# Reordering the per-expert tail of the MoE loop: activation turn moved to the gate bank, token scatter deferred into the next expert's pass

A Trainium2 kernel in raw Bass, reviewed for correctness before it was run.

## The reference

~~~python
import math
import jax, jax.numpy as jnp
from jax import lax
import numpy as np
D_MODEL = 1024
BATCH = 1
SEQ = 256
DEPTH = 1
D_MIX = D_MODEL
ATT_HEADS = 8
HEAD_DIM = 64
D_ATT = ATT_HEADS * HEAD_DIM
CONV_GROUPS = 8
D_CONV = D_MIX - D_ATT
CONV_WIDTH = 31
Q_BLOCK = 128
N_EXPERTS = 32
TOP_K = 4
D_FF = 1024
SWIGLU_LIMIT = 7.0
SWIGLU_ALPHA = 1.702
RMS_EPS = 1e-6
LN_EPS = 1e-5
MASK_VALUE = -1e30
D_IN = 3 * D_ATT + ATT_HEADS + 2 * D_CONV
kernel_name = "hybrid_fox_conformer_moe_layer"
def rmsnorm(x, g):
    xf = x.astype(jnp.float32)
    y = xf * lax.rsqrt(jnp.mean(xf * xf, axis=-1, keepdims=True) + RMS_EPS)
    return (y * g.astype(jnp.float32)).astype(x.dtype)
def layernorm(x, g, b):
    xf = x.astype(jnp.float32)
    mu = jnp.mean(xf, axis=-1, keepdims=True)
    var = jnp.mean(jnp.square(xf - mu), axis=-1, keepdims=True)
    y = (xf - mu) * lax.rsqrt(var + LN_EPS)
    return (y * g.astype(jnp.float32) + b.astype(jnp.float32)).astype(x.dtype)
def forgetting_attention(q, k, v, log_f):
    B, H, T, Dh = q.shape
    scale = 1.0 / math.sqrt(Dh)
    c = lax.cumsum(log_f, axis=2)
    k_pos = jnp.arange(T)
    n_blocks = T // Q_BLOCK
    def one_block(i):
        start = i * Q_BLOCK
        q_blk = lax.dynamic_slice_in_dim(q, start, Q_BLOCK, axis=2)
        c_blk = lax.dynamic_slice_in_dim(c, start, Q_BLOCK, axis=2)
        s = jnp.einsum('bhqd,bhkd->bhqk', q_blk, k).astype(jnp.float32) * scale
        s = s + c_blk[..., :, None] - c[..., None, :]
        q_pos = start + jnp.arange(Q_BLOCK)
        causal = k_pos[None, :] <= q_pos[:, None]
        s = jnp.where(causal, s, MASK_VALUE)
        p = jax.nn.softmax(s, axis=-1).astype(v.dtype)
        return jnp.einsum('bhqk,bhkd->bhqd', p, v)
    o = lax.map(one_block, jnp.arange(n_blocks))
    o = jnp.transpose(o, (1, 0, 3, 2, 4))
    return o.reshape(B, T, H * Dh)
def conformer_conv(glu_in, w_dw, b_dw, ln_g, ln_b):
    a, g = jnp.split(glu_in, 2, axis=-1)
    u = a * jax.nn.sigmoid(g)
    y = lax.conv_general_dilated(
        u, w_dw[:, None, :], window_strides=(1,),
        padding=[(CONV_WIDTH - 1, 0)],
        dimension_numbers=('NWC', 'WIO', 'NWC'),
        feature_group_count=D_CONV) + b_dw
    y = layernorm(y, ln_g, ln_b)
    return jax.nn.silu(y)
def moe_ffn(x, w_router, b_router, w_gu, b_gu, w_down, b_down):
    logits = (x @ w_router + b_router).astype(jnp.float32)
    top_vals, top_idx = lax.top_k(logits, TOP_K)
    top_w = jax.nn.softmax(top_vals, axis=-1)
    gates = jnp.sum(jax.nn.one_hot(top_idx, N_EXPERTS, dtype=jnp.float32)
                    * top_w[..., None], axis=1).astype(x.dtype)
    def expert(acc, params):
        wgu_e, bgu_e, wd_e, bd_e, gate_e = params
        h = x @ wgu_e + bgu_e
        hg, hu = h[:, :D_FF], h[:, D_FF:]
        hg = jnp.minimum(hg, SWIGLU_LIMIT)
        hu = jnp.clip(hu, -SWIGLU_LIMIT, SWIGLU_LIMIT)
        act = (hu + 1.0) * (hg * jax.nn.sigmoid(SWIGLU_ALPHA * hg))
        y = act @ wd_e + bd_e
        return acc + gate_e[:, None] * y, None
    acc0 = jnp.zeros_like(x)
    out, _ = lax.scan(expert, acc0, (w_gu, b_gu, w_down, b_down, gates.T))
    return out
def setup_inputs(seed: int = 0) -> dict:
    key = jax.random.key(seed)
    ks = jax.random.split(key, 20)
    f32 = jnp.float32
    nrm = lambda k, shape, s: jax.random.normal(k, shape, f32) * s
    return {
        "x": nrm(ks[0], (BATCH, SEQ, D_MODEL), 1.0),
        "norm_mix_g": 1.0 + nrm(ks[1], (D_MODEL,), 0.02),
        "w_in": nrm(ks[2], (D_MODEL, D_IN), D_MODEL ** -0.5),
        "b_f": jax.random.uniform(ks[3], (ATT_HEADS,), f32, 1.0, 5.0),
        "b_glu": nrm(ks[4], (2 * D_CONV,), 0.02),
        "w_dw": nrm(ks[5], (CONV_WIDTH, D_CONV), CONV_WIDTH ** -0.5),
        "b_dw": nrm(ks[6], (D_CONV,), 0.02),
        "ln_g": 1.0 + nrm(ks[7], (D_CONV,), 0.02),
        "ln_b": nrm(ks[8], (D_CONV,), 0.02),
        "w_out": nrm(ks[9], (D_MIX, D_MODEL), D_MIX ** -0.5),
        "norm_ffn_g": 1.0 + nrm(ks[10], (D_MODEL,), 0.02),
        "w_router": nrm(ks[11], (D_MODEL, N_EXPERTS), D_MODEL ** -0.5),
        "b_router": nrm(ks[12], (N_EXPERTS,), 0.01),
        "w_gu": nrm(ks[13], (N_EXPERTS, D_MODEL, 2 * D_FF), D_MODEL ** -0.5),
        "b_gu": nrm(ks[14], (N_EXPERTS, 2 * D_FF), 0.02),
        "w_down": nrm(ks[15], (N_EXPERTS, D_FF, D_MODEL), D_FF ** -0.5),
        "b_down": nrm(ks[16], (N_EXPERTS, D_MODEL), 0.02),
        "norm_final_g": 1.0 + nrm(ks[17], (D_MODEL,), 0.02),
    }
def reference(x, norm_mix_g, w_in, b_f, b_glu, w_dw, b_dw, ln_g, ln_b, w_out,
              norm_ffn_g, w_router, b_router, w_gu, b_gu, w_down, b_down,
              norm_final_g):
    B, T, D = x.shape
    h = x
    for _ in range(DEPTH):
        xn = rmsnorm(h, norm_mix_g)
        proj = xn @ w_in
        o0 = 0
        q = proj[..., o0:o0 + D_ATT]; o0 += D_ATT
        k = proj[..., o0:o0 + D_ATT]; o0 += D_ATT
        v = proj[..., o0:o0 + D_ATT]; o0 += D_ATT
        f_logit = proj[..., o0:o0 + ATT_HEADS]; o0 += ATT_HEADS
        glu_in = proj[..., o0:o0 + 2 * D_CONV] + b_glu
        heads = lambda t: jnp.transpose(t.reshape(B, T, ATT_HEADS, HEAD_DIM), (0, 2, 1, 3))
        log_f = jax.nn.log_sigmoid((f_logit + b_f).astype(jnp.float32))
        log_f = jnp.transpose(log_f, (0, 2, 1))
        att_o = forgetting_attention(heads(q), heads(k), heads(v), log_f)
        conv_o = conformer_conv(glu_in, w_dw, b_dw, ln_g, ln_b)
        mixed = jnp.concatenate([att_o, conv_o], axis=-1)
        h = h + mixed @ w_out
        hn = rmsnorm(h, norm_ffn_g).reshape(B * T, D)
        h = h + moe_ffn(hn, w_router, b_router, w_gu, b_gu, w_down, b_down).reshape(B, T, D)
    return rmsnorm(h, norm_final_g)
_drawn_inputs = setup_inputs
def setup_inputs(seed=0):
    import zlib
    import numpy as np
    out = dict(_drawn_inputs(seed))
    spreads = {}
    factors = {'b_gu': 5.555, 'b_down': 6.379, 'norm_final_g': 2.869}
    for name, (base, spread) in spreads.items():
        noise = np.random.default_rng([zlib.crc32(name.encode()), seed]).standard_normal(out[name].shape)
        drawn = base * np.exp(spread * noise) if base else spread * noise
        out[name] = __import__('jax').numpy.asarray(drawn.astype(out[name].dtype))
    for name, factor in factors.items():
        out[name] = (out[name] * factor).astype(out[name].dtype)
    return out
~~~

## The kernel before

This version passed the check below.

Parts that the change does not touch are left out, as marked.

~~~python
from contextlib import ExitStack
import concourse.bass as bass
import numpy as np
from concourse import mybir
F32 = mybir.dt.float32
BF16 = mybir.dt.bfloat16
I32 = mybir.dt.int32
U32 = mybir.dt.uint32
ALU = mybir.AluOpType
ACT = mybir.ActivationFunctionType
AX = mybir.AxisListType
P = 128
TOP_K = 4
Q_BLOCK = 128
SWIGLU_LIMIT = 7.0
SWIGLU_ALPHA = 1.702
RMS_EPS = 1e-6
LN_EPS = 1e-5
MASK_VALUE = -1e30
SLOTS = 21
SLOT = 2048
CAP = 64
def hybrid_layer(nc, x, norm_mix_g, w_in, b_f, b_glu, w_dw, b_dw, ln_g, ln_b, w_out, norm_ffn_g,
                 w_router, b_router, w_gu, b_gu, w_down, b_down, norm_final_g, out):
    _, SEQ, D = x.shape
    HEADS = b_f.shape[0]
    D_CONV = b_dw.shape[0]
    D_ATT = D - D_CONV
    DH = D_ATT // HEADS
    TAPS = w_dw.shape[0]
    E = w_router.shape[1]
    D_FF = w_down.shape[1]
    TB = SEQ // P
    KB = D // P
    CB = D_CONV // P
    FB = D_FF // P
    HALF = D // 2
    PAD = TAPS - 1
    SCALE = float(DH) ** -0.5
    assert SEQ == 2 * P == 2 * Q_BLOCK and D == D_FF == 1024 and D_ATT == D_CONV == HALF == 512
    assert DH == 64 and SEQ % CAP == 0 and E <= P
    PIECES = ["glu_a", "glu_g", "q", "k", "v", "out_conv", "out_att"]
    PIECE_COLS = {"q": 0, "k": D_ATT, "v": 2 * D_ATT,
                  "glu_a": 3 * D_ATT + HEADS, "glu_g": 3 * D_ATT + HEADS + D_CONV}
    F_COL = 3 * D_ATT
    FIRST_PIECE = SLOTS - 1 - 2 * len(PIECES)
    UP_CHUNKS, DOWN_CHUNKS = KB, FB // 2
    CHUNKS = UP_CHUNKS + DOWN_CHUNKS
    assert FIRST_PIECE == 6
    UNROLL = next(u for u in range(1, E + 1) if u * CHUNKS % SLOTS == 0)
    LOOP_FROM = E % UNROLL
    LOOPS = E // UNROLL
    ROUNDS = UNROLL * CHUNKS // SLOTS
    def slot_of(e, i):
        return (CHUNKS * e + i) % SLOTS
    def uses_of(e, i):
        s = slot_of(e, i)
        piece_before = FIRST_PIECE <= s < SLOTS - 1 and (s - FIRST_PIECE) % 2 == 0
        return int(piece_before) + (CHUNKS * e + i) // SLOTS + 1
    GROUPS = [(0, [0, 1, 2, 3]), (0, [4, 5, 6, 7])] + [(1, [h, h + 1]) for h in range(0, HEADS, 2)]
    with ExitStack() as ctx:
        def sb(name, shape, dt):
            return ctx.enter_context(nc.sbuf_tensor(name, shape, dt))
        def sem(name):
            return ctx.enter_context(nc.semaphore(name))
        ring = sb("ring", [P, (SLOTS - 1) * SLOT], F32)
        region_q = sb("region_q", [P, 2048], F32)
        region_k = sb("region_k", [P, 2048], F32)
        region_x = sb("region_x", [P, 2048], F32)
        region_m = sb("region_m", [P, 4224], F32)
        CONV_Y, T1_PARTS = 2176, 1536
        x_sb = region_q[:, :].rearrange("p (t d) -> p t d", t=TB)
        q_aug = region_q[:, :].rearrange("p (h t) -> p h t", h=HEADS)
        hn = region_q[:, :].rearrange("p (t d) -> p t d", t=TB)
        gate_h, sig_h, up_h = (region_q[:, 512 * n:512 * (n + 1)] for n in range(3))
        result = hn
        xn = region_k[:, :].rearrange("p (t d) -> p t d", t=TB)
# ... lines 78 to 82 left out
        tok_t = region_x[:, 0:512].rearrange("p (k c) -> p k c", k=KB)
        act_t_flat, y_sb, scatter_flat = (region_x[:, 512 * n:512 * (n + 1)] for n in (1, 2, 3))
        act_t = act_t_flat.rearrange("p (j n) -> p j n", j=4)
        scatter_sb = scatter_flat.rearrange("p (j n) -> p j n", j=4)
        bdown_sb = region_x[:, 512:1536]
        v_sb = region_m[:, 0:1024].rearrange("p (s n) -> p s n", s=TB)
# ... lines 89 to 96 left out
        ROWS_SLOT, DECAY_SLOT, BGU_SLOT = 3, 4, 5
# ... lines 98 to 102 left out
        X_SLOT = FIRST_PIECE + 2 * PIECES.index("q")
        x_again = ring[:, X_SLOT * SLOT:(X_SLOT + 1) * SLOT].rearrange("p (t d) -> p t d", t=TB)
        bgu_parts = sb("bgu_parts", [96, 2, 1024], BF16)
        bias_sel = sb("bias_sel", [96, E // 2, P], BF16)
        ident = sb("ident", [P, P], F32)
        ident_b = sb("ident_b", [P, P], BF16)
        causal = sb("causal", [P, P], BF16)
# ... lines 110 to 116 left out
        G_MIX, B_A, B_G, B_DW, LN_G, LN_B, G_FFN = 0, 8, 12, 16, 20, 24, 28
# ... lines 118 to 144 left out
        resid = ctx.enter_context(nc.psum_tensor("resid", [P, TB, D], F32))
        work = ctx.enter_context(nc.psum_tensor("work", [P, 4, 512], F32))
        GATE_BANK, UP_BANK, TURN_BANK, OUT_BANK = range(4)
        S_BANKS, T_BANK, O_BANK = (1, 2), 3, 0
# ... lines 149 to 176 left out
        BANK_OF = {n: (n - 1) % 4 for n in range(1, 10)} | {10: 1, 11: 3}
        MEAN_BANK = VAR_BANK = 0
        HT_BANKS = ((1, 2), (0, 1))
        LOGITS_BANK, CHOICE_BANK = 3, 2
# ... lines 181 to 210 left out
        def _(sp):
# ... lines 212 to 218 left out
            for name in PIECES:
# ... lines 220 to 227 left out
                if name == "glu_g":
                    src = b_gu.rearrange("(e g) (u h n) -> g u e h n", g=2, u=2, h=2)
                    for part in range(3):
                        for g in range(2):
                            for u in range(2):
                                c = (2 * g + u) * HALF
                                sp.dma_start(bgu_raw[32 * part:32 * part + 32, c:c + HALF], src[g, u]).then_inc(bgu_in, 16)
            released = {"glu_a": (proj_done, 5), "glu_g": (proj_done, 5), "q": (proj_done, 7), "k": (proj_done, 9),
                        "v": (proj_done, 11), "out_conv": (conv_added, 1), "out_att": (h_done, 3)}
# ... lines 237 to 267 left out
        def _(pool):
            nc.gpsimd.memset(ident[:, :], 0.0).then_inc(ident_step, 1)
            pool.wait_ge(ident_step, 1)
            nc.gpsimd.affine_select(out=ident[:, :], in_=ident[:, :], compare_op=ALU.not_equal, fill=1.0,
# ... lines 272 to 336 left out
        def _(act):
# ... lines 338 to 348 left out
            act.wait_ge(vecs_turned, 1)
            nc.scalar.activation(cols[:, :], work[:, 3, 0:36], ACT.Copy).then_inc(cols_ready, 1)
            nc.scalar.activation(dw_cols[:, :, :], work[:, 3, 64:64 + 32 * CB].rearrange("p (c j) -> p c j", c=CB)[:, :, 0:TAPS],
                                 ACT.Copy).then_inc(cols_ready, 1)
            act.dma_start(wr_sb[:, :, :], w_router.rearrange("(k p) n -> p k n", p=P)).then_inc(router_in, 16)
            act.dma_start(br_row[:, :], b_router.partition_broadcast(P)).then_inc(router_in, 16)
# ... lines 355 to 364 left out
            for c in range(CB):
# ... lines 366 to 371 left out
                nc.scalar.activation(conv_y[:, c, :], u_pad[:, c, 0:SEQ], ACT.Identity, scale=dw_cols[:, c, 0:1],
                                     bias=cols[:, B_DW + c:B_DW + c + 1]).then_inc(taps_started, 1)
                nc.scalar.activation(conv_odd[:, c, :], u_pad[:, c, 1:1 + SEQ], ACT.Copy, scale=dw_cols[:, c, 1:2]).then_inc(taps_started, 1)
                if c == 1:
                    act.wait_ge(bgu_in, 16 * 12)
                    nc.scalar.activation(flat[0:96, :], bgu_raw[0:96, :], ACT.Copy).then_inc(bgu_cast, 1)
            act.wait_ge(decay_ready, 2)
            act.wait_ge(aug_zeroed, 4)
            act.dma_start(q_aug[DH:DH + 1, :, :], fg[:, 2, :]).then_inc(decay_in, 16)
            act.dma_start(k_aug[DH + 1:DH + 2, :, :], fg[:, 3, :]).then_inc(decay_in, 16)
            for rows, rests in ((slice(32, 64), 1), (slice(64, 96), 2)):
                act.wait_ge(bgu_rest, rests)
                nc.scalar.activation(flat[rows, :], bgu_raw[rows, :], ACT.Copy).then_inc(bgu_cast, 1)
            def split_heads(n):
                dst, first = (q_aug if n < 8 else k_aug), 4 * (n % 2)
                act.wait_ge(proj_done, n)
                for odd in range(2):
                    h = first + odd
                    done = nc.scalar.activation(
                        dst[0:DH, h:h + 3:2, :],
                        work[DH * odd:DH * odd + DH, BANK_OF[n], :].rearrange("p (c t) -> p c t", c=2), ACT.Copy)
                done.then_inc(proj_copied, 1)
            split_heads(6)
            act.wait_ge(bgu_rest, 3)
            nc.scalar.activation(flat[64:96, :], bgu_raw[64:96, :], ACT.Copy).then_inc(bgu_cast, 1)
            split_heads(7)
            act.dma_start(x_again, x[0, :, :].rearrange("(t p) d -> p t d", p=P)).then_inc(x_again_in, 16)
            split_heads(8)
            split_heads(9)
            def copy_values(n):
                act.wait_ge(proj_done, n)
                nc.scalar.activation(v_sb[:, n - 10, :], work[:, BANK_OF[n], :], ACT.Copy).then_inc(proj_copied, 1)
            copy_values(10)
            act.wait_ge(centred, 1)
# ... lines 406 to 418 left out
            def copy_output(qb):
                act.wait_ge(att_done, 2 if qb == 0 else len(GROUPS))
                nc.scalar.activation(att_y[:, :, qb * P:(qb + 1) * P], work[:, O_BANK, :].rearrange("p (k t) -> p k t", k=4),
                                     ACT.Copy).then_inc(att_copied, 1)
            exps(0)
            act.wait_ge(var_ready, 1)
# ... lines 425 to 437 left out
            def square_h(t):
                if t == 0:
                    act.wait_ge(h_copied, 1)
                    act.wait_ge(conv_ready, 1)
                else:
                    act.wait_ge(h1_copied, 2)
                mean_square(hn[:, t, :], region_m[:, 1024:2048] if t == 0 else region_m[:, T1_PARTS:T1_PARTS + 1024],
                            stat[:, 8 + t:9 + t], h_squared)
            def root_h(t):
                act.wait_ge(h_mean, t + 1)
                nc.scalar.activation(stat[:, 12 + t:13 + t], stat[:, 10 + t:11 + t], ACT.Sqrt).then_inc(h_root, 1)
            def copy_h1(half):
                act.wait_ge(h_done, 2 + half)
                nc.scalar.activation(hn[:, 1, half * HALF:(half + 1) * HALF], resid[:, 1, half * HALF:(half + 1) * HALF],
                                     ACT.Copy).then_inc(h1_copied, 1)
            def cast_part(t, n):
                if n == 0:
                    act.wait_ge(h_scale, t + 1)
                    nc.scalar.activation(hn_parts[t][:, 0, :], resid[:, t, :], ACT.Copy, scale=stat[:, 14 + t:15 + t]).then_inc(part_act, 1)
                else:
                    act.wait_ge(part_dve, t + 1)
                    nc.scalar.activation(hn_parts[t][:, 1, :], hn[:, t, :], ACT.Copy).then_inc(part_act, 1)
            def copy_logits(t):
                act.wait_ge(logits_done, t + 1)
                nc.scalar.activation(logits_t[:, t * P:(t + 1) * P], work[0:E, 3, t * P:(t + 1) * P], ACT.Copy)\
                    .then_inc(logits_t_ready, 1)
            square_h(0)
# ... lines 465 to 469 left out
            copy_h1(0)
            copy_logits(0)
            cast_part(0, 1)
            copy_h1(1)
            square_h(1)
            root_h(1)
            cast_part(1, 0)
            copy_logits(1)
            cast_part(1, 1)
            act.dma_start(final_gain, norm_final_g.partition_broadcast(P)).then_inc(final_gain_in, 16)
            act.wait_ge(top_diff, 1)
            nc.scalar.activation(top_w[:, 1, :, :], top_w[:, 0, :, :], ACT.Exp).then_inc(top_exp, 1)
            act.wait_ge(gates_turned, 1)
            act.wait_ge(moe_zeroed, 2)
            nc.scalar.activation(gates_t[0:E, :], work[0:E, TURN_BANK, 0:SEQ], ACT.Copy).then_inc(gates_t_ready, 1)
            def expert_pass(n):
                act.wait_ge(gate_clamped, n + 1)
                nc.scalar.activation(sig_h, gate_h, ACT.Sigmoid, scale=SWIGLU_ALPHA).then_inc(sig_ready, 1)
                act.wait_ge(weighted_turned, n + 1)
                nc.scalar.activation(scatter_flat, work[:, TURN_BANK, :], ACT.Copy).then_inc(scatter_ready, 1)
                act.wait_ge(act_turned, n + 1)
                nc.scalar.activation(act_t_flat, work[:, TURN_BANK, :], ACT.Copy).then_inc(act_t_ready, 1)
                act.wait_ge(slots_used, n * CHUNKS + CHUNKS)
                nc.scalar.activation(y_sb, work[:, OUT_BANK, :], ACT.Copy).then_inc(y_ready, 1)
            experts(act, lambda e, k, turn: expert_pass(e))
            total = extras(act, lambda e, r, o: expert_pass(o + E))
            nc.scalar.activation(stat[:, 15:16], stat[:, 14:15], ACT.Sqrt).then_inc(o_root, 1)
            for t in range(TB):
                act.wait_ge(scattered, total * (TB * (SEQ // CAP - 1)) + (TB * (E - 1) + t + 1))
                mean_square(resid[:, t, :], work[:, GATE_BANK:UP_BANK + 1, :].rearrange("p b n -> p (b n)"), stat[:, t:t + 1], o_squared)
                act.wait_ge(o_mean, t + 1)
                nc.scalar.activation(stat[:, 4 + t:5 + t], stat[:, 2 + t:3 + t], ACT.Sqrt).then_inc(o_root, 1)
        @block.vector
        def _(dve):
            V = nc.vector
            def inv_rms(n, src, mid, into, squared_sem, mean_sem, root_sem, scale_sem, roots_before=0):
                dve.wait_ge(squared_sem, n + 1)
                V.tensor_scalar(mid[0], src, 1.0 / D, RMS_EPS, ALU.mult, ALU.add).then_inc(mean_sem, 1)
                dve.wait_ge(root_sem, n + 1 + roots_before)
                V.reciprocal(into, mid[1]).then_inc(scale_sem, 1)
                dve.wait_ge(scale_sem, n + 1)
            for t in range(TB):
                inv_rms(t, stat[:, t:t + 1], (stat[:, 2 + t:3 + t], stat[:, 4 + t:5 + t]), stat[:, 6 + t:7 + t],
                        x_squared, x_mean, x_root, x_scale)
                V.tensor_scalar(xn[:, t, :], x_sb[:, t, :], stat[:, 6 + t:7 + t], None, ALU.mult).then_inc(xn_ready, 1)
            dve.wait_ge(cols_ready, 1)
            for n in range(4):
# ... lines 517 to 523 left out
            dve.wait_ge(decay_exp, 1)
            V.tensor_scalar(fg[:, 3, :], fg[:, 2, :], 1.0, None, ALU.add).then_inc(fg_step, 1)
            dve.wait_ge(decay_exp, 2)
            V.scalar_tensor_tensor(fg[:, 5, :], fg[:, 0, :], 0.0, fg[:, 4, :], ALU.min, ALU.subtract).then_inc(fg_step, 1)
# ... lines 528 to 530 left out
            dve.wait_ge(fg_step, 5)
            V.tensor_scalar(fg[:, 2, :], fg[:, 4, :], 1.0 / SCALE, None, ALU.mult).then_inc(decay_ready, 1)
            V.tensor_scalar(fg[:, 3, :], fg[:, 4, :], -1.0 / SCALE, None, ALU.mult).then_inc(decay_ready, 1)
            FIRST = 2
            OPS = TAPS - FIRST + 1
            with dve.Fori(0, CB) as c:
                dve.wait_ge(taps_started, FIRST * c + FIRST)
                for j in range(FIRST, TAPS):
                    acc = (conv_y if j % 2 == 0 else conv_odd)[:, c, :]
                    if j >= FIRST + 2:
                        dve.wait_ge(tap_done, c * OPS + (j - FIRST - 1))
# ... lines 542 to 548 left out
            def row_max(g):
# ... lines 550 to 554 left out
                dve.wait_ge(max_step, g + 1)
                V.tensor_scalar(amax[:, g, 0:len(heads)], amax[:, g, 0:len(heads)], -SCALE, None, ALU.mult)\
                    .then_inc(max_ready, 1)
            def normalise(g):
# ... lines 559 to 574 left out
            dve.wait_ge(var_done, 1)
            V.tensor_scalar(ln_s[:, 0, :], work[:, VAR_BANK, 0:SEQ], LN_EPS, None, ALU.add).then_inc(var_ready, 1)
            normalise(0)
            dve.wait_ge(root_ready, 1)
# ... lines 579 to 604 left out
            dve.wait_ge(count_ready, 3)
            then(V.tensor_scalar(expert_no[:, :], count[:, 0:E], -1.0, None, ALU.add))
            dve.wait_ge(router_in, 32)
            def copy_h_turned(t, g):
# ... lines 609 to 615 left out
            def less_first_part(t):
                dve.wait_ge(part_act, 2 * t + 1)
                V.scalar_tensor_tensor(hn[:, t, :], resid[:, t, :], stat[:, 14 + t:15 + t], hn_parts[t][:, 0, :],
                                       ALU.mult, ALU.subtract).then_inc(part_dve, 1)
            def choose(t):
# ... lines 621 to 630 left out
            dve.wait_ge(h_done, 1)
            V.tensor_copy(hn[:, 0, :], resid[:, 0, :]).then_inc(h_copied, 1)
            copy_h_turned(0, 0)
            copy_h_turned(0, 1)
            scale_h(0)
            less_first_part(0)
            copy_h_turned(1, 0)
            choose(0)
            copy_h_turned(1, 1)
            scale_h(1)
            less_first_part(1)
            choose(1)
            dve.wait_ge(places_done, 1)
            V.tensor_tensor(place[:, :, 0:E], work[:, TURN_BANK, 0:TB * E].rearrange("p (t e) -> p t e", t=TB), chosen[:, :, :],
                            ALU.mult).then_inc(place_ready, 1)
            dve.wait_ge(place_ready, 1)
            def select_tokens(e, r, g):
                dve.wait_ge(gathered, g)
                for t in range(TB):
                    done = V.tensor_scalar(select[:, t, :], count[:, bass.ds(r * CAP, CAP)], place[:, t, bass.ds(e, 1)], None,
                                           ALU.is_equal)
                done.then_inc(select_ready, 1)
            def weigh_tokens(e, r, g):
                dve.wait_ge(gathered, g + 1)
                for t in range(TB):
                    done = V.tensor_scalar(weighted[:, t, CAP:2 * CAP], count[:, bass.ds(r * CAP, CAP)],
                                           place[:, t, bass.ds(e, 1)], gates[:, t, bass.ds(e, 1)], ALU.is_equal, ALU.mult)
                done.then_inc(weighted_ready, 1)
            def expert_pass(n):
                dve.wait_ge(slots_used, n * CHUNKS + UP_CHUNKS)
                V.tensor_scalar(gate_h, work[:, GATE_BANK, :], SWIGLU_LIMIT, None, ALU.min).then_inc(gate_clamped, 1)
                V.tensor_scalar(up_h, work[:, UP_BANK, :], SWIGLU_LIMIT, -SWIGLU_LIMIT, ALU.min, ALU.max).then_inc(up_clamped, 1)
                dve.wait_ge(gate_clamped, n + 1)
                dve.wait_ge(sig_ready, n + 1)
                V.tensor_tensor(sig_h, sig_h, gate_h, ALU.mult).then_inc(glu_ready, 1)
                dve.wait_ge(glu_ready, n + 1)
                dve.wait_ge(up_clamped, n + 1)
                V.scalar_tensor_tensor(up_h, up_h, 1.0, sig_h, ALU.add, ALU.mult).then_inc(act_ready, 1)
            def copy_tokens(g):
                dve.wait_ge(gathered, g + 1)
                V.tensor_tensor(tok_t, work[:, OUT_BANK, :].rearrange("p (k c) -> p k c", k=KB),
                                cols[:, G_FFN:G_FFN + KB].unsqueeze(2).to_broadcast([P, KB, CAP]), ALU.mult).then_inc(tok_t_ready, 1)
# ... lines 673 to 677 left out
            then(V.reduce_sum(top_s[:, 0, :], top_w[:, 1, :, :], AX.X))
            then(V.reciprocal(top_s[:, 1, :], top_s[:, 0, :]))
            then(V.tensor_tensor(top_w[:, 2, :, :], top_w[:, 1, :, :], top_s[:, 1, :].unsqueeze(2).to_broadcast([P, TB, TOP_K]),
                                 ALU.mult))
            for t in range(TB):
                then(V.tensor_tensor(onehot[:, 1, t, :, :], onehot[:, 0, t, :, :],
                                     top_w[:, 2, t, :].unsqueeze(2).to_broadcast([P, TOP_K, E]), ALU.mult))
            V.tensor_reduce(gates[:, :, :], onehot[:, 1, :, :, :].rearrange("p t k e -> p t e k"), AX.X, ALU.add)\
                .then_inc(gates_ready, 1)
            dve.wait_ge(gates_ready, 1)
            then(V.tensor_scalar(over_f[:, 0, :], work[0:1, TURN_BANK, TB * E:TB * E + E], float(CAP), None, ALU.is_gt))
            then(V.memset(over_f[:, 3, :], 1.0))
            then(V.tensor_tensor_scan(over_f[:, 1, :], over_f[:, 3, :], over_f[:, 0, :], 0.0, ALU.mult, ALU.add))
            then(V.tensor_tensor(over_f[:, 2, :], over_f[:, 1, :], over_f[:, 0, :], ALU.subtract))
            then(V.tensor_copy(over[:, 0, :], over_f[:, 0, :]))
            then(V.tensor_copy(over[:, 1, :], over_f[:, 2, :]))
            V.tensor_copy(over_all[:, :], over_f[:, 1, E - 1:E]).then_inc(over_ready, 1)
            def expert(e, k, turn):
                weigh_tokens(e, 0, e)
                select_tokens(e + 1, 0, e + 1)
                expert_pass(e)
                copy_tokens(e + 1)
            experts(dve, expert)
            def extra(e, r, o):
                select_tokens(e, r, o + (E + 1))
                copy_tokens(o + (E + 1))
                weigh_tokens(e, r, o + (E + 1))
                expert_pass(o + E)
            extras(dve, extra)
            dve.wait_ge(final_gain_in, 16)
            for t in range(TB):
                inv_rms(t, stat[:, t:t + 1], (stat[:, 2 + t:3 + t], stat[:, 4 + t:5 + t]), stat[:, 6 + t:7 + t],
                        o_squared, o_mean, o_root, o_scale, roots_before=1)
                V.scalar_tensor_tensor(result[:, t, :], resid[:, t, :], stat[:, 6 + t:7 + t], final_gain,
                                       ALU.mult, ALU.mult).then_inc(result_ready, 1)
        @block.tensor
        def _(pe):
            def mm(out_, lhsT, rhs, start, stop):
                return nc.tensor.matmul(out_, lhsT, rhs, start=start, stop=stop, skip_group_check=True)
            def keep_warm(n, out_):
                for _ in range(n):
                    mm(out_, ident[:, :], ident[:, :], True, True)
            pe.wait_ge(ident_ready, 1)
            keep_warm(10, resid[:, 0, 0:P])
            def turn_normed(n):
                t, g = n // 2, n % 2
                pe.wait_ge(xn_ready, t + 1)
                for j in range(4):
                    last = nc.tensor.transpose(work[:, n, j * P:(j + 1) * P], xn[:, t, (4 * g + j) * P:(4 * g + j + 1) * P], ident[:, :])
                last.then_inc(xn_turned, 1)
            turn_normed(0)
            turn_normed(1)
            pe.wait_ge(vecs_in, 16 * 6)
            nc.tensor.transpose(work[:, 3, 0:36], vec_rows, ident[0:36, 0:36])
            pe.wait_ge(dw_in, 16)
            for c in range(CB):
                last = nc.tensor.transpose(work[:, 3, 64 + 32 * c:64 + 32 * c + TAPS], dw_rows[:, c * P:(c + 1) * P],
                                           ident[0:TAPS, 0:TAPS])
            last.then_inc(vecs_turned, 1)
            turn_normed(2)
# ... lines 738 to 741 left out
            def columns(bank, at, name, c):
                for kb in range(KB):
                    last = mm(work[:, bank, at:at + SEQ], piece(name)[:, kb, c * P:(c + 1) * P], xn_t[:, kb, :], kb == 0, kb == KB - 1)
                return last
            keep_warm(4, resid[:, 0, 0:P])
            pe.wait_ge(xnt_ready, 4)
            pe.wait_ge(wf_in, 16)
            for kb in range(KB):
                last = mm(work[0:HEADS, 0, 0:SEQ], wf_sb[:, kb, :], xn_t[:, kb, :], kb == 0, kb == KB - 1)
            last.then_inc(proj_done, 1)
            arrived("glu_a")
# ... lines 753 to 761 left out
            for n in range(6, 10):
                name = "q" if n < 8 else "k"
                if n % 2 == 0:
                    arrived(name)
# ... lines 766 to 769 left out
            def values(n):
                for kb in range(KB):
                    last = mm(work[:, BANK_OF[n], :], xn_t[:, kb, (n - 10) * P:(n - 9) * P], piece("v")[:, kb, :], kb == 0, kb == KB - 1)
                last.then_inc(proj_done, 1)
            arrived("v")
# ... lines 775 to 777 left out
            for t in range(TB):
                for h in range(2):
                    last = mm(resid[:, t, h * HALF:(h + 1) * HALF], ident[:, :], x_again[:, t, h * HALF:(h + 1) * HALF], True, False)
            last.then_inc(x_added, 1)
            pe.wait_ge(consts_ready, 5)
            pe.wait_ge(proj_copied, 9)
            pe.wait_ge(tap_done, CB * (TAPS - 1))
            for c in range(CB):
                last = mm(work[:, MEAN_BANK, 0:SEQ], mean_w[:, :], conv_y[:, c, :], c == 0, c == CB - 1)
            last.then_inc(mean_done, 1)
            def scores(g):
# ... lines 789 to 793 left out
                for n, h in enumerate(heads):
                    mm(work[:, bank, n * w:n * w + keys], q_aug[:, h, qb * P:(qb + 1) * P], k_aug[:, h, 0:keys], True, False)
                    last = mm(work[:, bank, n * w + qb * P:n * w + keys], ident_b[:, :], causal[:, :], False, True)
                last.then_inc(scores_done, 1)
            def turn(g):
                pe.wait_ge(probs_ready, g + 1)
                if g >= 1:
                    pe.wait_ge(probs_t_ready, g)
                else:
                    pe.wait_ge(proj_copied, 11)
                for b in range(4):
                    last = nc.tensor.transpose(work[:, T_BANK, b * P:(b + 1) * P], probs(g)[:, b * P:(b + 1) * P], ident[:, :])
                last.then_inc(probs_turned, 1)
            def weigh_values(g):
# ... lines 808 to 812 left out
                for h in heads:
                    to = work[DH * (h % 2):DH * (h % 2) + DH, O_BANK, (h // 2) * P:(h // 2 + 1) * P]
                    for s in range(qb + 1):
                        last = mm(to, v_sb[:, s, h * DH:(h + 1) * DH], probs_t[:, g % 2, b * P:(b + 1) * P], s == 0, s == qb)
                        b += 1
                last.then_inc(att_done, 1)
# ... lines 819 to 829 left out
            for c in range(CB):
                last = mm(work[:, VAR_BANK, 0:SEQ], mean_w[:, :], ln_tmp[:, c, :], c == 0, c == CB - 1)
            last.then_inc(var_done, 1)
            values(11)
# ... lines 834 to 870 left out
            def turn_h(t, g):
                if t == 0:
                    pe.wait_ge(h_copied, 1)
                    pe.wait_ge(exp_done, len(GROUPS))
                else:
                    pe.wait_ge(h1_copied, g + 1)
                    if g > 0:
                        pe.wait_ge(ht_ready, 1)
                for j in range(4):
                    last = nc.tensor.transpose(work[:, HT_BANKS[t][g], j * P:(j + 1) * P], hn[:, t, (4 * g + j) * P:(4 * g + j + 1) * P],
                                               ident[:, :])
                last.then_inc(h_turned, 1)
            def route(t, blocks):
                for kb in blocks:
                    last = mm(work[0:E, LOGITS_BANK, t * P:(t + 1) * P], wr_sb[:, kb, :], h_t[:, kb, t * P:(t + 1) * P],
                              kb == 0, kb == KB - 1)
                return last
            def turn_logits(t):
                pe.wait_ge(logits_t_ready, t + 1)
                if t > 0:
                    pe.wait_ge(chosen_ready, t)
                nc.tensor.transpose(work[:, CHOICE_BANK, t * E:(t + 1) * E], logits_t[:, t * P:(t + 1) * P], ident[0:E, 0:E])\
                    .then_inc(logits_turned, 1)
            turn_h(0, 0)
# ... lines 895 to 910 left out
            turn_logits(1)
            keep_warm(12, work[:, GATE_BANK, 0:P])
            pe.wait_ge(chosen_ready, TB)
            for t in range(TB):
                for s in range(t + 1):
                    mm(work[:, TURN_BANK, t * E:(t + 1) * E], (upto if s == t else ones_b)[:, :], chosen_b[:, s, :], s == 0, s == t)
            for s in range(TB):
                last = mm(work[0:1, TURN_BANK, TB * E:TB * E + E], ones_b[:, 0:1], chosen_b[:, s, :], s == 0, s == TB - 1)
            last.then_inc(places_done, 1)
            def gather(g):
                pe.wait_ge(select_ready, g + 1)
                for kb in range(KB):
                    for n in range(3 * TB):
                        last = mm(work[:, OUT_BANK, kb * CAP:(kb + 1) * CAP], hn_parts[n // 3][:, n % 3, kb * P:(kb + 1) * P],
                                  select[:, n // 3, :], n == 0, n == 3 * TB - 1)
                last.then_inc(gathered, 1)
            def turn_gates():
                pe.wait_ge(gates_ready, 1)
                pe.wait_ge(over_ready, 1)
                for t in range(TB):
                    last = nc.tensor.transpose(work[0:E, TURN_BANK, t * P:(t + 1) * P], gates[:, t, :], ident[:, :])
                last.then_inc(gates_turned, 1)
            def add_bdown():
                pe.wait_ge(bdown_in, 16)
                for t in range(TB):
                    for h in range(2):
                        mm(resid[:, t, h * HALF:(h + 1) * HALF], gates_t[:, t * P:(t + 1) * P], bdown_sb[:, h * HALF:(h + 1) * HALF], False, False)
            def slot_arrived(k, i, turn):
                pe.wait_ge(slot_full[slot_of(k, i)], turn * (16 * ROUNDS) + 16 * uses_of(k, i))
            def expert_pass(e, n, g, next_g, arrived_chunk, slot, is_first=False):
                for bank in (GATE_BANK, UP_BANK):
                    mm(work[:, bank, :], bias_sel[:, e // 2, :], bgu_parts[:, e % 2, bank * 512:(bank + 1) * 512], True, False)
                pe.wait_ge(tok_t_ready, g + 1)
                for kb in range(KB):
                    if is_first and kb == KB // 2:
                        turn_gates()
                    arrived_chunk(kb)
                    w = chunk(slot(kb))
                    for bank in (GATE_BANK, UP_BANK):
                        for h in range(2):
                            c = bank * D_FF + h * HALF
                            last = mm(work[CAP * h:CAP * (h + 1), bank, :], tok_t[:, kb, :], w[:, c:c + HALF], False, kb == KB - 1)
                    last.then_inc(slots_used, 1)
                if is_first:
                    pe.wait_ge(gates_t_ready, 1)
                pe.wait_ge(weighted_ready, n + 1)
                for h in range(2):
                    for t in range(TB):
                        last = nc.tensor.transpose(work[:, TURN_BANK, (h * TB + t) * P:(h * TB + t + 1) * P],
                                                   weighted[:, t, (1 - h) * CAP:(1 - h) * CAP + P], ident[:, :])
                last.then_inc(weighted_turned, 1)
                if next_g is not None:
                    gather(next_g)
                if is_first:
                    add_bdown()
                pe.wait_ge(act_ready, n + 1)
                pe.wait_ge(scatter_ready, n + 1)
                for j in range(4):
                    last = nc.tensor.transpose(work[:, TURN_BANK, j * P:(j + 1) * P], up_h[:, j * P:(j + 1) * P], ident[:, :])
                last.then_inc(act_turned, 1)
                pe.wait_ge(act_t_ready, n + 1)
                if next_g is not None:
                    pe.wait_ge(tok_t_ready, next_g + 1)
                for m in range(DOWN_CHUNKS):
                    arrived_chunk(UP_CHUNKS + m)
                    w = chunk(slot(UP_CHUNKS + m))
                    for b in range(2):
                        f = 2 * m + b
                        lhsT = act_t[:, f % 4, (f // 4) * CAP:(f // 4 + 1) * CAP]
                        for h in range(2):
                            last = mm(work[CAP * h:CAP * (h + 1), OUT_BANK, :], lhsT, w[:, b * D + h * HALF:b * D + (h + 1) * HALF],
                                      f == 0, f == FB - 1)
                    last.then_inc(slots_used, 1)
                pe.wait_ge(y_ready, n + 1)
                for t in range(TB):
                    for h in range(2):
                        last = mm(resid[:, t, h * HALF:(h + 1) * HALF], scatter_sb[:, h * TB + t, :], y_sb, False, False)
                    last.then_inc(scattered, 1)
            keep_warm(6, work[:, GATE_BANK, 0:P])
            pe.wait_ge(part_pool, TB)
            gather(0)
            pe.wait_ge(bias_sel_ready, 3)
            pe.wait_ge(bgu_cast, 4)
            experts(pe, lambda e, k, turn: expert_pass(e, e, e, e + 1, lambda i: slot_arrived(k, i, turn), lambda i: slot_of(k, i),
                                                       is_first=(k == 0 and LOOP_FROM > 0)))
            def extra(e, r, o):
                gather(o + (E + 1))
                expert_pass(e, o + E, o + (E + 1), None,
                            lambda i: pe.wait_ge(slot_full[slot_of(E, i)], o * 16 + 16 * uses_of(E, i)), lambda i: slot_of(E, i))
            extras(pe, extra)
_INS = ["x", "norm_mix_g", "w_in", "b_f", "b_glu", "w_dw", "b_dw", "ln_g", "ln_b", "w_out", "norm_ffn_g",
        "w_router", "b_router", "w_gu", "b_gu", "w_down", "b_down", "norm_final_g"]
def kernel(**inputs):
    import concourse.bacc as bacc
    from concourse.bass_utils import run_bass_kernel_spmd
    nc = bacc.Bacc("TRN2", target_bir_lowering=False, num_devices=1, dynamic_dma_scratch_size=1024)
    arrays, args = {}, []
    for name in _INS:
        a = np.ascontiguousarray(inputs[name])
        arrays[f"in_{name}"] = a
        args.append(nc.dram_tensor(f"in_{name}", a.shape, mybir.dt.from_np(a.dtype), kind="ExternalInput").ap())
    result = nc.dram_tensor("result", inputs["x"].shape, F32, kind="ExternalOutput").ap()
    hybrid_layer(nc, *args, result)
    return run_bass_kernel_spmd(nc, [arrays], core_ids=[0]).results[0]["result"]
~~~

## The change

The change takes PE stalls out of each expert pass by no longer waiting for that expert's own `y_ready` before moving on. The scatter of expert n-1 into `resid` now runs inside expert n's pass, one token block on each side of the activation transposes. Those transposes move to `GATE_BANK`, which is free once the clamps have read it, so they no longer queue behind the weighted-selection transposes in `TURN_BANK`. The scalar engine's copies are reordered to match, and `weigh_tokens` is keyed to `weighted_turned`, the actual last reader of `weighted`.

~~~diff
--- before.py
+++ after.py
@@ -49,8 +49,9 @@
     assert FIRST_PIECE == 6
     UNROLL = next(u for u in range(1, E + 1) if u * CHUNKS % SLOTS == 0)
     LOOP_FROM = E % UNROLL
     LOOPS = E // UNROLL
+    assert LOOP_FROM > 0
     ROUNDS = UNROLL * CHUNKS // SLOTS
     def slot_of(e, i):
         return (CHUNKS * e + i) % SLOTS
     def uses_of(e, i):
@@ -484,12 +485,12 @@
             nc.scalar.activation(gates_t[0:E, :], work[0:E, TURN_BANK, 0:SEQ], ACT.Copy).then_inc(gates_t_ready, 1)
             def expert_pass(n):
                 act.wait_ge(gate_clamped, n + 1)
                 nc.scalar.activation(sig_h, gate_h, ACT.Sigmoid, scale=SWIGLU_ALPHA).then_inc(sig_ready, 1)
+                act.wait_ge(act_turned, n + 1)
+                nc.scalar.activation(act_t_flat, work[:, GATE_BANK, :], ACT.Copy).then_inc(act_t_ready, 1)
                 act.wait_ge(weighted_turned, n + 1)
                 nc.scalar.activation(scatter_flat, work[:, TURN_BANK, :], ACT.Copy).then_inc(scatter_ready, 1)
-                act.wait_ge(act_turned, n + 1)
-                nc.scalar.activation(act_t_flat, work[:, TURN_BANK, :], ACT.Copy).then_inc(act_t_ready, 1)
                 act.wait_ge(slots_used, n * CHUNKS + CHUNKS)
                 nc.scalar.activation(y_sb, work[:, OUT_BANK, :], ACT.Copy).then_inc(y_ready, 1)
             experts(act, lambda e, k, turn: expert_pass(e))
             total = extras(act, lambda e, r, o: expert_pass(o + E))
@@ -649,10 +650,11 @@
                 for t in range(TB):
                     done = V.tensor_scalar(select[:, t, :], count[:, bass.ds(r * CAP, CAP)], place[:, t, bass.ds(e, 1)], None,
                                            ALU.is_equal)
                 done.then_inc(select_ready, 1)
-            def weigh_tokens(e, r, g):
-                dve.wait_ge(gathered, g + 1)
+            def weigh_tokens(e, r, n, is_first=False):
+                if not is_first:
+                    dve.wait_ge(weighted_turned, n)
                 for t in range(TB):
                     done = V.tensor_scalar(weighted[:, t, CAP:2 * CAP], count[:, bass.ds(r * CAP, CAP)],
                                            place[:, t, bass.ds(e, 1)], gates[:, t, bass.ds(e, 1)], ALU.is_equal, ALU.mult)
                 done.then_inc(weighted_ready, 1)
@@ -692,17 +694,17 @@
             then(V.tensor_copy(over[:, 0, :], over_f[:, 0, :]))
             then(V.tensor_copy(over[:, 1, :], over_f[:, 2, :]))
             V.tensor_copy(over_all[:, :], over_f[:, 1, E - 1:E]).then_inc(over_ready, 1)
             def expert(e, k, turn):
-                weigh_tokens(e, 0, e)
+                weigh_tokens(e, 0, e, is_first=(k == 0))
                 select_tokens(e + 1, 0, e + 1)
                 expert_pass(e)
                 copy_tokens(e + 1)
             experts(dve, expert)
             def extra(e, r, o):
                 select_tokens(e, r, o + (E + 1))
                 copy_tokens(o + (E + 1))
-                weigh_tokens(e, r, o + (E + 1))
+                weigh_tokens(e, r, o + E)
                 expert_pass(o + E)
             extras(dve, extra)
             dve.wait_ge(final_gain_in, 16)
             for t in range(TB):
@@ -934,8 +936,15 @@
                 pe.wait_ge(bdown_in, 16)
                 for t in range(TB):
                     for h in range(2):
                         mm(resid[:, t, h * HALF:(h + 1) * HALF], gates_t[:, t * P:(t + 1) * P], bdown_sb[:, h * HALF:(h + 1) * HALF], False, False)
+            def scatter(n, t):
+                if t == 0:
+                    pe.wait_ge(scatter_ready, n + 1)
+                    pe.wait_ge(y_ready, n + 1)
+                for h in range(2):
+                    last = mm(resid[:, t, h * HALF:(h + 1) * HALF], scatter_sb[:, h * TB + t, :], y_sb, False, False)
+                last.then_inc(scattered, 1)
             def slot_arrived(k, i, turn):
                 pe.wait_ge(slot_full[slot_of(k, i)], turn * (16 * ROUNDS) + 16 * uses_of(k, i))
             def expert_pass(e, n, g, next_g, arrived_chunk, slot, is_first=False):
                 for bank in (GATE_BANK, UP_BANK):
@@ -950,25 +959,32 @@
                         for h in range(2):
                             c = bank * D_FF + h * HALF
                             last = mm(work[CAP * h:CAP * (h + 1), bank, :], tok_t[:, kb, :], w[:, c:c + HALF], False, kb == KB - 1)
                     last.then_inc(slots_used, 1)
+                if next_g is not None:
+                    if not is_first:
+                        pe.wait_ge(y_ready, n)
+                    gather(next_g)
+                if is_first:
+                    add_bdown()
+                elif next_g is not None:
+                    scatter(n - 1, 0)
+                pe.wait_ge(act_ready, n + 1)
+                for j in range(4):
+                    last = nc.tensor.transpose(work[:, GATE_BANK, j * P:(j + 1) * P], up_h[:, j * P:(j + 1) * P], ident[:, :])
+                last.then_inc(act_turned, 1)
+                if next_g is not None and not is_first:
+                    scatter(n - 1, 1)
                 if is_first:
                     pe.wait_ge(gates_t_ready, 1)
+                else:
+                    pe.wait_ge(scatter_ready, n)
                 pe.wait_ge(weighted_ready, n + 1)
                 for h in range(2):
                     for t in range(TB):
                         last = nc.tensor.transpose(work[:, TURN_BANK, (h * TB + t) * P:(h * TB + t + 1) * P],
                                                    weighted[:, t, (1 - h) * CAP:(1 - h) * CAP + P], ident[:, :])
                 last.then_inc(weighted_turned, 1)
-                if next_g is not None:
-                    gather(next_g)
-                if is_first:
-                    add_bdown()
-                pe.wait_ge(act_ready, n + 1)
-                pe.wait_ge(scatter_ready, n + 1)
-                for j in range(4):
-                    last = nc.tensor.transpose(work[:, TURN_BANK, j * P:(j + 1) * P], up_h[:, j * P:(j + 1) * P], ident[:, :])
-                last.then_inc(act_turned, 1)
                 pe.wait_ge(act_t_ready, n + 1)
                 if next_g is not None:
                     pe.wait_ge(tok_t_ready, next_g + 1)
                 for m in range(DOWN_CHUNKS):
@@ -980,24 +996,23 @@
                         for h in range(2):
                             last = mm(work[CAP * h:CAP * (h + 1), OUT_BANK, :], lhsT, w[:, b * D + h * HALF:b * D + (h + 1) * HALF],
                                       f == 0, f == FB - 1)
                     last.then_inc(slots_used, 1)
-                pe.wait_ge(y_ready, n + 1)
-                for t in range(TB):
-                    for h in range(2):
-                        last = mm(resid[:, t, h * HALF:(h + 1) * HALF], scatter_sb[:, h * TB + t, :], y_sb, False, False)
-                    last.then_inc(scattered, 1)
             keep_warm(6, work[:, GATE_BANK, 0:P])
             pe.wait_ge(part_pool, TB)
             gather(0)
             pe.wait_ge(bias_sel_ready, 3)
             pe.wait_ge(bgu_cast, 4)
             experts(pe, lambda e, k, turn: expert_pass(e, e, e, e + 1, lambda i: slot_arrived(k, i, turn), lambda i: slot_of(k, i),
-                                                       is_first=(k == 0 and LOOP_FROM > 0)))
+                                                       is_first=(k == 0)))
+            for t in range(TB):
+                scatter(E - 1, t)
             def extra(e, r, o):
                 gather(o + (E + 1))
                 expert_pass(e, o + E, o + (E + 1), None,
                             lambda i: pe.wait_ge(slot_full[slot_of(E, i)], o * 16 + 16 * uses_of(E, i)), lambda i: slot_of(E, i))
+                for t in range(TB):
+                    scatter(o + E, t)
             extras(pe, extra)
 _INS = ["x", "norm_mix_g", "w_in", "b_f", "b_glu", "w_dw", "b_dw", "ln_g", "ln_b", "w_out", "norm_ffn_g",
         "w_router", "b_router", "w_gu", "b_gu", "w_down", "b_down", "norm_final_g"]
 def kernel(**inputs):
~~~

## The check

The check is the build for the chip, then a run in the instruction-level simulator with its race detector on. The run must end, and the outputs must be finite and agree with the reference within bounds. The ways it can end:

A. it passes
B. a data race: two accesses to the same memory (SBUF, PSUM or DRAM) that nothing orders, a PSUM bank conflict among them
C. a semaphore race: a wait that different increments can meet, or an increment or clear that is not ordered with a wait and can change what the wait sees
D. deadlock or hang: instructions wait on each other for ever, whether the build finds the cycle, the simulator stops, or the run times out
E. NaN or inf turns up in an output or on the way
F. wrong values: finite, but they differ from the reference by more than the check allows
G. a read of memory that was never written or still holds another tile's data, or an access out of bounds
H. the build refuses the kernel: no space, an operand or instruction that the hardware rules do not allow, or a check of the builder such as low-precision accumulation
I. the chip stops the program with an error

## The review, before the run

With the asserted sizes and E = 32: CHUNKS = 12, UNROLL = 7, LOOP_FROM = 4, LOOPS = 4. Pass 0 is therefore peeled, and `is_first=(k == 0)` names it alone.

**`gates_t` in pass 0 (least trust).** ACT writes it: `nc.scalar.activation(gates_t[0:E, :], ...).then_inc(gates_t_ready, 1)`. PE reads it as lhsT in `add_bdown`, whose only wait is `pe.wait_ge(bdown_in, 16)`. Before the change, `pe.wait_ge(gates_t_ready, 1)` came ahead of the weighted transposes and so ahead of `add_bdown`. Now `add_bdown()` follows the up-projection and `gather(1)` directly, while the `gates_t_ready` wait comes later, after the activation transposes, where it protects only `TURN_BANK`.

A transitive order could replace it, so each PE wait of pass 0 before `add_bdown` was followed back:
- `tok_t_ready` 1 comes from DVE `copy_tokens`, which needs `gathered` 1.
- `gates_ready` and `over_ready` in `turn_gates` come from DVE and precede the ACT copy.
- `select_ready` 2 comes from `select_tokens(1)`, which needs only `gathered` 1.
- `slot_full` and `bdown_in` are DMA arrivals. Their issue code is partly hidden, but the ACT lines after the `gates_t` copy are visible and issue no DMA there. Nothing suggests another engine holds the b_down load for `gates_t_ready`.

The first ACT-derived order that reaches the copy is `act_ready` 1 (`gates_t` copy, sigmoid, `sig_ready`, DVE, `act_ready`). PE waits for that on the line after `add_bdown`, too late. Four chunks and 48 gather matmuls lie in between, so the values would usually be right in time, but no semaphore orders this write and read. A race detector should report it.

**`weighted` in pass 0.** The old `dve.wait_ge(gathered, 1)` also put DVE after PE's `part_pool` wait. `is_first` drops it. If a Pool memset of `weighted`, or an alias, relied on that chain, this is a second unordered pair. The declaration is hidden.

**`bdown_sb` against `act_t_flat`/`y_sb`.** They share `region_x` 512:1536. `add_bdown` precedes the transposes that signal `act_turned`, and ACT waits for that before writing `act_t_flat`. Safe.

**`GATE_BANK`.** DVE's read ends before `act_ready` n+1, since `glu_ready` waits on `gate_clamped`. ACT's read ends before PE's `act_t_ready` n+1 wait, which precedes the next bias matmul. Safe.

**`TURN_BANK`.** PE waits `scatter_ready` n before the weighted transposes of pass n, and `gates_t_ready` in pass 0. Safe.

**`OUT_BANK`.** `pe.wait_ge(y_ready, n)` precedes `gather`. `tok_t_ready` next_g+1 precedes the down matmuls. Extras follow a `scatter` that has waited on `y_ready`. Safe.

**`scatter_sb`, `y_sb`.** Both halves of scatter n-1 precede the weighted transposes and down matmuls of pass n. ACT waits on `weighted_turned` n+1 and `slots_used` 12n+12 before overwriting them. Safe.

**`weighted` in later passes and extras.** `weighted_turned` n means transposes 0..n-1 are finished. Extras use n = o + E, which is the right count. Safe.

**`tok_t`, `up_h`.** In the experts' passes `gathered` n+2 follows the up matmuls of pass n; in extras it follows those of pass n-1. DVE's next `up_h` write waits for `slots_used` 12(n+1)+8, after the transposes. Safe.

**Counts.** `scattered` rises by two per expert: passes 1..31 scatter experts 0..30, and the tail scatters expert 31 before extras. The final wait 2·31+t+1 holds, and each extra adds two.

**Deadlock.** ACT's order (`act_turned`, `weighted_turned`, `slots_used`) matches PE's. DVE's `weigh_tokens(n)` needs only pass n-1. No cycle.

**Numerics and build.** Start flags are unchanged, and the fp32 transposes fill the bank before a fresh start. `resid` accumulates bias first, then experts in order. `n - 1` is taken on a loop expression; `//` and `%` are already used on it.

A 8%, B 84%, C 2%, D 1%, E 1%, F 1%, G 2%, H 1%, I 0%.
Forecast: B.

## The result

The version failed with a data race.

~~~text
RaceCondition: Single-core race (core 0)
READ(spare) without proper synchronization with prior op WRITE(spare) which is Activation instruction #87, but this READ is only synchronized with Activation instructions through #86.
Prior Instruction I-1404 : ACT Activation wait:S[moe_zeroed]>=2 out=[dt.float32@spare_set:[[768, 32], [1, 256]]] in=[dt.float32@work_set+1024:[[2048, 32], [1, 256]], 0, 1, 0] func=ActivationFunctionType.Copy  update:S[gates_t_ready]++1
Current Instruction I-3409 :  PE Matmult wait:S[bdown_in]>=16 out=[dt.float32@resid_set:[[2048, 128], [1, 512]]] in=[dt.float32@region_x_set+512:[[2048, 128], [1, 512]], dt.float32@spare_set:[[768, 128], [1, 128]]] start_tensor_calc=False stop_tensor_calc=False tile_size=(128, 128) tile_position=(0, 0) 
~~~

## The repair

A later version passed the same check. Against the failing version:

~~~diff
--- before.py
+++ after.py
@@ -928,18 +928,19 @@
                 last.then_inc(gathered, 1)
             def turn_gates():
                 pe.wait_ge(gates_ready, 1)
                 pe.wait_ge(over_ready, 1)
                 for t in range(TB):
                     last = nc.tensor.transpose(work[0:E, TURN_BANK, t * P:(t + 1) * P], gates[:, t, :], ident[:, :])
                 last.then_inc(gates_turned, 1)
             def add_bdown():
                 pe.wait_ge(bdown_in, 16)
+                pe.wait_ge(gates_t_ready, 1)
                 for t in range(TB):
                     for h in range(2):
                         mm(resid[:, t, h * HALF:(h + 1) * HALF], gates_t[:, t * P:(t + 1) * P], bdown_sb[:, h * HALF:(h + 1) * HALF], False, False)
             def scatter(n, t):
                 if t == 0:
                     pe.wait_ge(scatter_ready, n + 1)
                     pe.wait_ge(y_ready, n + 1)
                 for h in range(2):
                     last = mm(resid[:, t, h * HALF:(h + 1) * HALF], scatter_sb[:, h * TB + t, :], y_sb, False, False)
@@ -968,21 +969,19 @@
                     add_bdown()
                 elif next_g is not None:
                     scatter(n - 1, 0)
                 pe.wait_ge(act_ready, n + 1)
                 for j in range(4):
                     last = nc.tensor.transpose(work[:, GATE_BANK, j * P:(j + 1) * P], up_h[:, j * P:(j + 1) * P], ident[:, :])
                 last.then_inc(act_turned, 1)
                 if next_g is not None and not is_first:
                     scatter(n - 1, 1)
-                if is_first:
-                    pe.wait_ge(gates_t_ready, 1)
-                else:
+                if not is_first:
                     pe.wait_ge(scatter_ready, n)
                 pe.wait_ge(weighted_ready, n + 1)
                 for h in range(2):
                     for t in range(TB):
                         last = nc.tensor.transpose(work[:, TURN_BANK, (h * TB + t) * P:(h * TB + t + 1) * P],
                                                    weighted[:, t, (1 - h) * CAP:(1 - h) * CAP + P], ident[:, :])
                 last.then_inc(weighted_turned, 1)
                 pe.wait_ge(act_t_ready, n + 1)
                 if next_g is not None:
~~~

## Which parts matter

Each of these was run through the same check:

- only the part of the repair at lines 937 to 937 (from `for t in range(TB):`) of the failing version: passed the check
- only the part of the repair at lines 977 to 979 (from `if is_first:`) of the failing version: failed with a data race, as before

## Why

**The fault.** ACT writes `gates_t` with `nc.scalar.activation(gates_t[0:E, :], work[0:E, TURN_BANK, 0:SEQ], ACT.Copy).then_inc(gates_t_ready, 1)`. PE reads it as the stationary operand in `add_bdown`: `mm(resid[:, t, h * HALF:(h + 1) * HALF], gates_t[:, t * P:(t + 1) * P], ...)`.

Before the change, `pe.wait_ge(gates_t_ready, 1)` stood ahead of the weighted transposes in pass 0, and `add_bdown()` came after them. That one wait served two purposes. It kept the transposes from overwriting `TURN_BANK` while ACT still read it, and by program order it also put the `gates_t` read after the write.

The change moved the wait down together with the transposes and moved `add_bdown()` up, still directly behind `gather(next_g)`. The wait kept only the first purpose. The one wait inside `add_bdown`, in front of its four matmuls, was `pe.wait_ge(bdown_in, 16)`, and no earlier PE wait reached the copy.

**How the message arises.** The prior instruction waits on `moe_zeroed`, reads `work_set+1024` (bank 2, `TURN_BANK`), writes 32 partitions by 256 columns of `spare`, and increments `gates_t_ready`. That is the `gates_t` copy. The current instruction is a PE Matmult with `wait:S[bdown_in]>=16`. It reads `region_x_set+512`, the first half of `bdown_sb`, and 128 columns of `spare` from offset 0, and writes `resid` from offset 0. That is t = 0, h = 0, the first matmul of `add_bdown`, which is reached only with `is_first`, that is in pass 0.

PE is known to be ordered after Activation #86, and the copy is #87. The activation just before the copy in ACT's stream is the `Exp` into `top_w`. PE's wait on `gates_ready` in `turn_gates` would carry that order through DVE; the DVE wait on `top_exp` is not printed, so this link is an inference.

The next order that reaches the copy is `act_ready` 1: copy, then sigmoid with `sig_ready`, then DVE, then `act_ready`. PE waits for it immediately after `add_bdown()`, which is too late.

**The repair.** The added line is `pe.wait_ge(gates_t_ready, 1)` inside `add_bdown`. Run alone, this part passed, so it is sufficient. It waits on the increment carried by the producing activation itself, so it cures the race and does not merely quiet the checker.

It closes no cycle. ACT's copy needs `gates_turned`, which PE signals in `turn_gates`, earlier in PE's own stream in the same pass. The run that passed agrees.

The second part deletes the later `gates_t_ready` wait and leaves `if not is_first`. Run alone, it failed as before, so it does not contribute to the cure. Once the wait is in `add_bdown`, which in pass 0 precedes the weighted transposes on PE, the later wait is a duplicate: PE has already seen the copy finish, and with it ACT's read of `TURN_BANK`.

**Not settled.** The runs do not show what `spare` held before the copy. Moving `add_bdown()` back below the weighted transposes is not run, and in the new order it would be wrong by the code: `bdown_sb` shares `region_x` with `act_t_flat`, which ACT may overwrite once `act_turned` is raised, and that now comes before the weighted transposes.

## On a chip

It could do harm: the Trainium skill (the big-picture architecture page) says engines run their own instruction streams and synchronise only through semaphores, so nothing would hold PE's read of `gates_t` behind ACT's copy, and stale gates would add a wrong `b_down` term to `resid` without an error. By the code, 16 up-projection matmuls and 48 gather matmuls stand between `turn_gates` and the read, so the copy would probably have finished by then and the harm would probably be rare; no timing and no chip run is shown.

## The review in hindsight

The forecast was right, and its first suspect was the cause. The deciding step was noticing that `add_bdown`'s "only wait is `pe.wait_ge(bdown_in, 16)`" and then following back each PE wait of pass 0 in front of it, instead of trusting the `gates_t_ready` wait that still stood in the same function. It found that `act_ready` 1 is the first order to reach the copy, and that PE waits for it one line too late. The tool's "only synchronized with Activation instructions through #86" agrees: the order PE held stopped just short of the copy.

The second suspicion, that dropping `gathered` for `weighted` in pass 0 might leave another unordered pair, did not hold. The repaired version keeps `is_first` in `weigh_tokens` and passed. The review had marked it as depending on a declaration that is left out, so this is no real flaw. Its closing of `TURN_BANK`, `OUT_BANK`, `scatter_sb` and the `scattered` counts is also consistent with the passing run.

## What to carry to other kernels

When a wait moves, list every later instruction on that engine that relied on it, not only the one it stood next to: one wait can guard the reuse of a PSUM bank and a read of the copied data at the same time. When a consumer is hoisted, follow back each wait that still precedes it and check that one of them reaches the producer's completion. A wait placed inside the helper that reads the buffer, as in the repair, travels with that read when the helper is moved again.
